# A change to a kernel

A Trainium2 kernel in raw Bass. Each change is traced through the code before it is run; then its result is given, and at the end why.

## The inputs

From the reference program:

~~~python
D_MODEL = 1024
BATCH = 1
SEQ = 256
DEPTH = 2
HEAD_DIM = 64
ROPE_DIM = HEAD_DIM // 4
ROPE_THETA = 500000.0
N_FOX_HEADS = 8
N_DSA_HEADS = 8
N_MOBA_HEADS = D_MODEL // HEAD_DIM
DSA_KV_RANK = 128
DSA_NOPE_DIM = HEAD_DIM - ROPE_DIM
DSA_V_DIM = HEAD_DIM
N_IDX_HEADS = 4
IDX_DIM = 64
DSA_TOPK_MAX = 256
MOBA_BLOCK = 256
MOBA_TOPB_MAX = 3
D_FF = 2816
CONV_WIDTH = 3
Q_BLOCK = 128
MOBA_Q_CHUNK = 16
EPS = 1e-6
N_EVEN = (DEPTH + 1) // 2
N_ODD = DEPTH // 2
FOX_WIDTH = N_FOX_HEADS * HEAD_DIM
DSA_WIDTH = N_DSA_HEADS * HEAD_DIM
EVEN_SIZES = (FOX_WIDTH, FOX_WIDTH, FOX_WIDTH, N_FOX_HEADS, DSA_WIDTH, DSA_KV_RANK, ROPE_DIM,
              N_IDX_HEADS * IDX_DIM, IDX_DIM, N_IDX_HEADS)
EVEN_IN_DIM = sum(EVEN_SIZES)
ODD_IN_DIM = 3 * N_MOBA_HEADS * HEAD_DIM
DEPTH_2 = 1
CHUNK = 64
QBLK = 128
P_DIM = 256
MLA_HEADS = 8
Q_LORA = 256
KV_LORA = 128
NOPE_D = 64
ROPE_D = 32
V_D = 64
ROPE_THETA_2 = 10000.0
ML_HEADS = 4
ML_HD = 128
ML_W = ML_HEADS * ML_HD
CONV_K = 4
def setup_inputs(seed=0):
    out = dict(first_inputs(seed))
    for name, value in second_inputs(seed + 1).items():
        if name != "x":
            out[name + "_2"] = value
    return out
def setup_inputs(seed=0):
    import zlib
    import numpy as np
    out = dict(_drawn_inputs(seed))
    spreads = {}
    factors = {'g_ckv': 4.686,
     'conv_b': 3.63,
     'q_norm_g_2': 3.416,
     'kv_norm_g_2': 2.883,
     'b_igate_2': 200.0,
     'b_router_group_2': 38.053,
     'b_router_expert_2': 15.023,
     'norm_ple_g_2': 68.219,
     'conv_b_2': 4.767,
     'mh_norm_g_2': 3.902,
     'ml_skip_2': 6.017,
     'norm_ffn_g_2': 3.465}
    for name, (base, spread) in spreads.items():
        noise = np.random.default_rng([zlib.crc32(name.encode()), seed]).standard_normal(out[name].shape)
        drawn = base * np.exp(spread * noise) if base else spread * noise
        out[name] = __import__('jax').numpy.asarray(drawn.astype(out[name].dtype))
    for name, factor in factors.items():
        out[name] = (out[name] * factor).astype(out[name].dtype)
    return out
~~~

## The kernel

This version passes the check below. Parts that the changes do not touch are left out, as marked.

~~~python
from contextlib import ExitStack
from itertools import chain
import numpy as np
import concourse.bass as bass
from concourse import mybir
ALU = mybir.AluOpType
ACT = mybir.ActivationFunctionType
F32 = mybir.dt.float32
F32R = mybir.dt.float32r
I32 = mybir.dt.int32
AX = mybir.AxisListType.X
P = 128
S = 256
# ... lines 14 to 55 left out
class Waits:
    def __init__(self, e):
        self.e, self.seen = e, {}
    def wait_ge(self, sem, value):
        if self.seen.get(sem.name, 0) < value:
# ... lines 61 to 69 left out
def build(nc, A, out):
    with ExitStack() as ctx:
        def sb(name, shape, dt=F32):
            return ctx.enter_context(nc.sbuf_tensor(name, shape, dt))
        def sem(name):
            return ctx.enter_context(nc.semaphore(name))
        bank = [ctx.enter_context(nc.psum_tensor(f"ps{i}", [P, 512], F32)) for i in range(8)]
        full = [sem(f"full{i}") for i in range(8)]
# ... lines 78 to 81 left out
        xs = sb("xs", [P, 2, DM])
        mix = xs
# ... lines 84 to 120 left out
        def opened(*shapes):
            room = ExitStack()
            stages[0] += 1
            return [room] + [room.enter_context(nc.sbuf_tensor(f"{n}_{stages[0]}", sh, dt)) for n, sh, dt in shapes]
        HH = (("hh", [P, 8, S], F32R), ("hl", [P, 8, S], F32R))
        QK = (("qT", [P, 8, S], F32), ("kT", [P, 8, S], F32))
        MH = (("mh", [P, 8, S], F32R), ("ml", [P, 8, S], F32R))
        W2 = (("wh", [P, 3, 1024], F32R), ("wl", [P, 3, 1024], F32R))
        PR = (("smb", [P, 3, 384], F32), ("pb", [P, 3, 384], F32), ("ptb", [P, 3, 384], F32))
        BIG = ("big", [P, 2, 3072], F32)
        SA = ("sA", [P, 2, 2048], F32)
        MBS = ("mb", [P, 2112], F32)
        wroom, wh, wl = opened(*W2)
        r1, big1, sA1, mb1, smb1, pb1, ptb1, tops = opened(BIG, SA, MBS, *PR, ("top", [P, 768], F32))
# ... lines 135 to 142 left out
        r1, big2, sA2, smb2, pb2, ptb2, qT2, kT2 = opened(BIG, ("sA", [P, 2, 1024], F32), *PR, *QK)
# ... lines 144 to 242 left out
        before = {}
# ... lines 244 to 282 left out
        own_d, own_a, own_p = Own(sem("dve_own")), Own(sem("act_own")), Own(sem("pool_own"))
        later, col = [], {}
        def small(dst, src):
            later.append((dst, src))
# ... lines 287 to 328 left out
        turns, use = [0] * 8, {}
        rot = [0]
        def filled(q, *name):
            b, n = use[name]
            q.wait_ge(full[b], n + 1)
            return bank[b]
        def emptied(q, *name):
            b, n = use[name]
            q.wait_ge(drained[b], n + 1)
        def of(sems, *name):
            return sems[use[name][0]]
# ... lines 340 to 378 left out
        hm = mix[:, :, 512:1024].rearrange("p t (h d) -> p t h d", d=P)
# ... lines 380 to 408 left out
        head_at = {h if h < 8 else h + 2: h for h in range(16)}
        G = {"fox": range(0, 8), "dsa": range(8, 16), "moba0": range(16, 24), "moba1": range(24, 32)}
# ... lines 411 to 417 left out
        def tensor(e):
            q = Waits(e)
            used = Count(w_used)
            def claim(b, *name):
                n = turns[b]
                turns[b] += 1
                use[name] = (b, n)
                if n:
                    q.wait_ge(drained[b], n)
                return bank[b]
            rotation = [4, 5, 6, 7]
            def take(*name):
                rot[0] += 1
                return claim(rotation[rot[0] % len(rotation)], *name)
            def mm(o, l, r, start, stop):
                return e.matmul(o, l, r, start=start, stop=stop)
            def tr(o, i):
                n = i.shape[0]
                return e.transpose(o, i, cst[0:n, C_ID:C_ID + n])
            def to_T(name, srcs):
                for i in range(0, len(srcs), 2):
                    b = take(name, i // 2)
                    part = srcs[i:i + 2]
                    M = part[0](0).shape[1]
                    for j, f in enumerate(part):
                        for t in range(2):
                            w = tr(b[0:M, j * S + t * P:j * S + (t + 1) * P], f(t))
                    w.then_inc(of(full, name, i // 2), 1)
            def norm_T(name, ready):
                for i in range(4):
                    for t in range(2):
                        ready(t, i // 2)
                    b = claim(i, name, i) if name in ("fn0", "fn1") else take(name, i)
                    for j in range(4):
                        k, t = 2 * i + j // 2, j % 2
                        w = tr(b[:, j * P:(j + 1) * P], x[:, t, k * P:(k + 1) * P])
# ... lines 454 to 466 left out
            def tok_steps(name, norm, c0, width, hh, hl, h2, l2, banks2):
                for c in range(4):
                    wh_, wl_ = weights(c0 + c, h2, l2, 2)
                    emptied(q, norm, c)
                    for kc in range(2):
                        k = 2 * c + kc
                        for t in range(2):
                            tk = slice(t * P, (t + 1) * P)
                            b = claim(banks2[t], name, t) if k == 0 else bank[banks2[t]]
# ... lines 476 to 485 left out
                    else:
                        chunk_done[c0 + c] = (of(full, name, 1), use[name, 1][1] + 1)
# ... lines 488 to 492 left out
            def gemm_fm(name, norm, c0, hh, hl, h2, l2, banks4, after=None):
                for c in range(4):
                    wh_, wl_ = weights(c0 + c, h2, l2, 2)
                    emptied(q, norm, c)
                    for kc in range(2):
                        k = 2 * c + kc
                        for m in range(4):
                            b = claim(banks4[m], name, m) if k == 0 else bank[banks4[m]]
# ... lines 501 to 509 left out
                    else:
                        chunk_done[c0 + c] = (of(full, name, 3), use[name, 3][1] + 1)
                    if after:
                        after()
            def out_steps(name, c0, ks, K, xh_, xl_, ready):
                for k in ks:
                    wh_, wl_ = weights(c0 + k, wh, wl)
                    ready(k)
                    for t in range(2):
# ... lines 519 to 522 left out
                        for a, v, n in terms:
                            first = a is xh_ and v is wh_
                            b = claim(2 * t + n, name, t, n) if k == 0 and first else bank[2 * t + n]
                            w = mm(b[:, :], a[:, k, tk], v[:, n * 512:(n + 1) * 512],
                                   k == 0 and first, k == K - 1 and a is xl_)
                            if k == K - 1 and a is xl_:
# ... lines 529 to 534 left out
                    else:
                        chunk_done[c0 + k] = (of(full, name, 1, 1), use[name, 1, 1][1] + 1)
# ... lines 537 to 540 left out
            def probs_T(g, pb):
# ... lines 542 to 545 left out
                b = take("pt", g)
                for c in range(3):
                    w = tr(b[:, c * P:(c + 1) * P], pb[:, g % 3, c * P:(c + 1) * P])
                w.then_inc(of(full, "pt", g), 1)
            def score_T(name, qf, kf):
                def f(h):
                    b = take("s", G[name][h])
# ... lines 553 to 555 left out
            def value_T(name, nh, dv, vals, bt, ptb):
                def f(h):
# ... lines 558 to 561 left out
                    w0 = mm(bank[bt[0]][:, c], ptb[:, g % 3, 0:P], vals(h, 0), True, True)
                    mm(bank[bt[1]][:, c], ptb[:, g % 3, P:2 * P], vals(h, 0), True, False)
                    w1 = mm(bank[bt[1]][:, c], ptb[:, g % 3, 2 * P:3 * P], vals(h, 1), False, True)
                    if h == nh - 1:
                        w0.then_inc(of(full, name, 0), 1)
                        w1.then_inc(of(full, name, 1), 1)
                        head_done[g] = (of(full, name, 1), use[name, 1][1] + 1)
# ... lines 569 to 572 left out
            def cumsum(name, v, n):
                b = take(name)
# ... lines 575 to 578 left out
            def side0():
# ... lines 580 to 582 left out
                for tile, n in enumerate(CVN):
                    b = take("cv", tile)
                    tr(b[:, 0:n], cvr[0:n, tile, :]).then_inc(of(full, "cv", tile), 1)
                q.wait_ge(s_posr, 1)
                b = take("pos")
                tr(b[:, 0:4], posr[:, :]).then_inc(of(full, "pos"), 1)
# ... lines 589 to 591 left out
                to_T("iqT", [lambda t, h=h: prj[:, t, 2200 + 64 * h:2264 + 64 * h] for h in range(4)])
                to_T("ikT", [lambda t: prj[:, t, 2456:2520]])
# ... lines 594 to 597 left out
                def index(t):
                    kw = P if t == 0 else S
                    for g in range(2):
                        b = take("idx", t, g)
# ... lines 602 to 607 left out
                to_T("krT", [lambda t: prj[:, t, 2184:2200]])
# ... lines 609 to 611 left out
                to_T("cT", [lambda t: ckn[:, t, :]])
# ... lines 613 to 619 left out
                for i in range(2):
                    b = take("dkT", i)
# ... lines 622 to 628 left out
                for t in range(2):
                    b = take("dv", t)
                    mm(b[:, :], cT[:, t * P:(t + 1) * P], uku[:, 384:896], True, True).then_inc(of(full, "dv", t), 1)
                    yield
                unit_done[u_uku] = (of(full, "dv", 1), use["dv", 1][1] + 1)
                q.wait_ge(s_cl, CLATE)
                to_T("pp", [lambda t, k=k: pp[:, t, k * P:(k + 1) * P] for k in range(2)])
            q.wait_ge(s_c0, 32)
            b = take("cv0")
            tr(b[:, 0:8], cvr[0:8, 0, :]).then_inc(of(full, "cv0"), 1)
            norm_T("an0", lambda t, n: q.wait_ge((s_x0, s_x1)[t], 16))
            side = side0()
            def even(i, banks2):
                return tok_steps(("even", i), "an0", c_even[i], EVEN[i], hh1, hl1, wh, wl, banks2)
            for i in range(3):
                for n, _ in enumerate(even(i, (2 * (i % 2), 2 * (i % 2) + 1))):
                    if n % 2:
                        next(side, None)
            proj = chain(even(3, (2, 3)), even(4, (6, 7)))
            next(proj)
            for i in (1, 2):
                emptied(q, ("even", i), 0)
                emptied(q, ("even", i), 1)
            emptied(q, "cum0")
            to_T("fqT", [lambda t, h=h: qa[:, t, h, :] for h in range(8)])
            next(proj)
            to_T("fkT", [lambda t, h=h: ka[:, t, h, :] for h in range(8)])
            next(proj)
            for n in ("fqT", "fkT"):
                for i in range(4):
                    emptied(q, n, i)
            half = [slice(64 * (h % 2), 64 * (h % 2) + 64) for h in range(8)]
            score = [score_T("fox", lambda h: fqT[0:66, h // 4, h % 4, :], lambda h: fkT[0:66, h, :]),
                     score_T("dsa", lambda h: dqT[half[h], h // 2, :], lambda h: dkT[half[h], h // 2, :])]
# ... lines 663 to 671 stand in the diff
            outp = iter(())
            for i in range(21):
                if i == 10:
                    for n in ("dqT", "dkT"):
                        emptied(q, n, 0)
                        emptied(q, n, 1)
                h = head_at.get(i)
                if h is not None:
                    score[h // 8](h % 8)
                next(proj, None)
                h = head_at.get(i - 2)
                if h is not None:
                    probs_T(h, pb1)
                if i < 5:
                    next(proj, None)
                if 14 <= i < 20:
                    next(outp)
                h = head_at.get(i - 3)
                if h is not None:
                    emptied(q, "pt", h)
                    if h == 0:
                        emptied(q, ("even", 3), 0)
                        emptied(q, ("even", 3), 1)
                    if h == 8:
                        emptied(q, "dv", 0)
                        emptied(q, "dv", 1)
# ... lines 698 to 705 stand in the diff
                    for _ in side:
                        pass
# ... lines 708 to 714 stand in the diff
            mixT(0, 1, "dsa")
            for _ in outp:
                pass
            for _ in out_steps((0, "out"), c_oute, range(4, 8), 8, mh1, ml1, mixed(0)):
                pass
            def ffn(l):
                norm_T(f"fn{l}", added((l, "out")))
                def scales():
                    yield
                    yield
                    row_scale(claim(0, "rb", f"fn{l}"), f"fn{l}", l + 1)
                    yield
                side = scales()
                for s in range(11):
                    gemm_fm(("ff", l, s), f"fn{l}", c_ffn[l] + 4 * s, hhf, hlf, wh, wl,
                            (0, 1, 2, 3) if s % 2 else (4, 5, 6, 7), lambda: next(side, None))
                out_proj(("ffo", l), c_ffn[l] + 44, 22, ffh, ffl, lambda k: q.wait_ge(s_ff, 11 * l + k // 2 + 1))
            ffn(0)
            norm_T("an1", added(("ffo", 0)))
            def odd(i, banks2):
                return tok_steps(("odd", i), "an1", c_odd[i], 512, hh2, hl2, wh, wl, banks2)
            def moba_T(g, j):
                c0 = 512 * g + 1024 * j
                q.wait_ge(s_ropep, 4 + 2 * g + j)
                to_T((("mqT", "mkT")[j], g), [lambda t, h=h: big2[:, t, c0 + h * P:c0 + (h + 1) * P] for h in range(4)])
            def moba_in(g):
                for n in ("mqT", "mkT"):
                    emptied(q, (n, g), 0)
                    emptied(q, (n, g), 1)
# ... lines 744 to 747 left out
            proj = chain(odd(3, (2, 3)), odd(4, (6, 7)), odd(5, (2, 3)))
            next(proj)
            moba_in(0)
            score = [score_T(f"moba{g}", lambda h, g=g: qT2[half[h], 4 * g + h // 2, :],
                             lambda h, g=g: kT2[half[h], 4 * g + h // 2, :]) for g in range(2)]
            value = [value_T(f"moba{g}", 8, 64, lambda h, t, g=g: big2[:, t, 2048 + 512 * g + h * 64:2112 + 512 * g + h * 64],
                             (6 * g, 6 * g + 1), ptb2) for g in range(2)]
            rotation[:] = [4, 5]
            outp = iter(())
            for i in range(21):
                if i == 10:
                    moba_in(1)
                h = head_at.get(i)
                if h is not None:
                    score[h // 8](h % 8)
                next(proj, None)
                h = head_at.get(i - 2)
                if h is not None:
                    probs_T(16 + h, pb2)
                if i < 10:
                    next(proj, None)
                if 14 <= i < 20:
                    next(outp)
                h = head_at.get(i - 3)
                if h is not None:
                    emptied(q, "pt", 16 + h)
                    if h % 8 == 0:
                        emptied(q, ("odd", 3 * (h // 8) + 2), 0)
                        emptied(q, ("odd", 3 * (h // 8) + 2), 1)
                    value[h // 8](h % 8)
# ... lines 778 to 784 stand in the diff
            mixT(1, 1, "moba1")
            for _ in outp:
                pass
            for _ in out_steps((1, "out"), c_outo, range(4, 8), 8, mh2, ml2, mixed(1)):
                pass
            ffn(1)
            norm_T("nm2", added(("ffo", 1)))
            gemm_tok("pj", "nm2", c_in2[0], 424, hh3, hl3, wh, wl, (0, 1))
            def side2():
                row_scale(take("rb", "nm2"), "nm2", 3)
                yield
                q.wait_ge(s_cqn, 1)
                for g in range(2):
                    b = take("cqT", g)
                    for j in range(2 if g == 0 else 1):
                        c = 2 * g + j
                        for t in range(2):
                            w = tr(b[:, j * S + t * P:j * S + (t + 1) * P], pj[:, t, c * P:(c + 1) * P])
                    w.then_inc(of(full, "cqT", g), 1)
                q.wait_ge(s_ropep, 8)
                b = take("krT2")
                for t in range(2):
                    w = mm(b[64:96, t * P:(t + 1) * P], pj[:, t, 384:416], cst[:, C_ID:C_ID + P], True, True)
                w.then_inc(of(full, "krT2"), 1)
                yield
                uq = unit_in(q, u_uq)[:, 0:1536].rearrange("p (k n) -> p k n", k=2)
                emptied(q, "cqT", 0)
                emptied(q, "cqT", 1)
                for t in range(2):
                    for g in range(2):
                        b = take("q2", t, g)
# ... lines 816 to 819 left out
                unit_done[u_uq] = (of(full, "q2", 1, 1), use["q2", 1, 1][1] + 1)
            side = side2()
            gemm_fm("xm", "nm2", c_in2[1], hh3, hl3, wh, wl, (0, 1, 2, 3), lambda: next(side, None))
            for _ in side:
                pass
            ukv = unit_in(q, u_ukv)
            for i in range(4):
                b = take("kT2", i)
# ... lines 828 to 831 left out
            for t in range(2):
                b = take("v2", t)
                mm(b[:, :], cqT[:, 2, t * P:(t + 1) * P], ukv[:, 0:1024].rearrange("p (h d) -> p h d", d=P)[:, :, 64:128],
                   True, True).then_inc(of(full, "v2", t), 1)
            unit_done[u_ukv] = (of(full, "v2", 1), use["v2", 1][1] + 1)
# ... lines 837 to 841 left out
            for t in range(2):
                b = take("mv", t)
# ... lines 844 to 848 left out
            to_T("q2T", [lambda t, h=h: q2[:, t, h, :] for h in range(8)])
            q.wait_ge(s_ab, 1)
            for c in range(2):
                for g in range(2):
                    b = take("abT", c, g)
                    for j in range(4):
                        h, t = 2 * g + j // 2, j % 2
                        w = tr(b[0:2, j * P:(j + 1) * P], ab[:, t, h, 2 * c:2 * c + 2])
                    w.then_inc(of(full, "abT", c, g), 1)
            q.wait_ge(s_xc, 2)
            for h in range(4):
                b = take("mqk", h)
# ... lines 861 to 863 left out
            unit_done[u_um] = (of(full, "mqk", 3), use["mqk", 3][1] + 1)
            def z_pieces():
                for m in range(4):
                    wh_, wl_ = weights(c_in2[2] + m, wh, wl, 8)
                    for k in range(8):
                        o = (claim(0, "z", m) if k == 0 else bank[0])[:, 0:S]
# ... lines 870 to 872 left out
                        if k == 7:
                            w.then_inc(of(full, "z", m), 1)
                            chunk_done[c_in2[2] + m] = (of(full, "z", m), use["z", m][1] + 1)
                        if k % 4 == 3:
                            yield
            def score_ml(h):
                b, b2 = take("sd", h), claim(1, "s", G["ml"][h])
# ... lines 880 to 885 left out
            value = {"mla": value_T("mla", 8, 64, lambda h, t: v2[:, t, h, :], (6, 7), ptb3),
                     "ml": value_T("ml", 4, P, lambda h, t: mix[:, t, 512 + h * P:512 + (h + 1) * P], (2, 3), ptb3)}
# ... lines 888 to 892 left out
            rotation[:] = [4, 5]
# ... lines 894 to 913 left out
            rotation[:] = [4, 5, 6, 7]
            mixT(2, 0, "mla")
# ... lines 916 to 918 left out
            for g in range(2):
                b = take("hmT", g)
                for j in range(4):
                    h, t = 2 * g + j // 2, j % 2
                    w = tr(b[:, j * P:(j + 1) * P], mix[:, t, 512 + h * P:512 + (h + 1) * P])
# ... lines 924 to 930 left out
            b = take("route")
# ... lines 932 to 944 left out
            unit_done[u_ple] = (of(full, "ple", 1, 1), use["ple", 1, 1][1] + 1)
            q.wait_ge(s_msk, 1)
            b = take("rank")
# ... lines 948 to 952 left out
            def gather(g, part):
                if part == 0 and g % 2 == 0:
                    q.wait_ge(s_sel, g // 2 + 1)
                for m in range(2 * part, 2 * part + 2):
                    b = take("xg", g, m)
# ... lines 958 to 962 left out
            def slot_rows(g):
                b, b2 = take("ScT", g), take("wsl", g)
                for j in range(4):
                    i, t = 2 * g + j // 2, j % 2
                    w = tr(b[:, j * P:(j + 1) * P], slots_of(i, t).bitcast(F32))
# ... lines 968 to 973 left out
            def gate_up(i):
                b = take("gu", i)
# ... lines 976 to 992 left out
                unit_done[u] = (of(full, "gu", i), use["gu", i][1] + 1)
            gu = Count(sem("gate_up_used"))
            def act_T(i):
                b = take("aT", i)
                emptied(q, "gu", i)
                for m in range(2):
                    w = tr(b[:, m * P:(m + 1) * P], fa[:, i % 2, m * P:(m + 1) * P])
                w.then_inc(of(full, "aT", i), 1)
            def down(i):
                emptied(q, "aT", i)
                for n in range(2):
                    b = take("dn", i, n)
# ... lines 1005 to 1013 left out
                for h in range(2):
                    unit_done[u_dn[2 * i + h]] = (of(full, "dn", i, 1), use["dn", i, 1][1] + 1)
            ysc = Count(s_ys)
            def scatter(i):
                emptied(q, "ScT", i // 2)
                for n in range(2):
                    emptied(q, "dn", i, n)
                    for t in range(2):
                        b = claim(2 * t + n, "moe", t, n) if i == 0 else bank[2 * t + n]
                        for v in (ysh, ysl):
                            w = mm(b[:, :], ScT[:, i % 4, t * P:(t + 1) * P], v[:, i % 2, n * 512:(n + 1) * 512],
                                   i == 0 and v is ysh, i == 15 and v is ysl)
# ... lines 1026 to 1063 left out
        def scalar(e):
# ... lines 1065 to 1070 left out
            def split_hi(upto, h2):
                while hi[0] < upto:
                    c = hi[0]
                    u, half, n, _ = chunks[c]
                    src = unit_in(q, u)[:, half * n:(half + 1) * n]
                    if c >= 3:
                        q.wait_ge(*chunk_done[c - 3])
                    copy(h2[:, c % 3, 0:n], src).then_inc(w_hi, 1)
# ... lines 1079 to 1089 left out
            def norm_T(name, hh, c0=None, h2=None):
                if c0 is not None and name != "an0":
                    split_hi(c0 + 1, h2)
                emptied(q, *(("cv0",) if name == "an0" else ("cv", 0)))
                for i in range(4):
                    if c0 is None and i % 2 == 0:
                        continue
                    b = filled(q, name, i)
                    for j in range(2):
# ... lines 1099 to 1101 left out
                        if c0 is not None:
# ... lines 1103 to 1107 left out
                if c0 is not None:
# ... lines 1109 to 1117 left out
            def mix_hi(layer, g, mh):
                b = filled(q, (layer, "mixT", g), 0)
                copy(mh[:, 4 * g:4 * g + 2, :].rearrange("p k s -> p (k s)"), b[:, :]).then_inc(s_mhi, 1)
            def evac_P(g, ptb):
                b = filled(q, "pt", g)
                if g >= 3:
                    q.wait_ge(*head_done[g - 3])
                copy(ptb[:, g % 3, :], b[:, 0:384]).then_inc(of(drained, "pt", g), 1)
# ... lines 1126 to 1185 left out
                        w = act(big1[:, t, 2048:2524], b[:, 0:476], ACT.Copy, scale=r)
                    elif i < 3:
                        w = act((qa, ka)[i - 1][:, t, :, 0:64], b[:, :].rearrange("p (h d) -> p h d", d=64), ACT.Copy, scale=r)
                    elif i == 3:
                        w = act(big1[:, t, 1024:1536], b[:, :], ACT.Copy, scale=r)
                    else:
                        w = act(big1[:, t, 1544:2048], b[:, 0:504], ACT.Copy, scale=r)
                    w.then_inc(of(drained, ("even", i), t), 1)
            def ahead(c0, n):
                for c in range(n):
                    split_hi(c0 + c + 3, wh)
                    yield
                    yield
            norm_T("an0", hh1, 0, wh)
            roots("an0", 2, [x[:, t, :] for t in range(2)], xs)
            side = side0()
            for i in range(3):
                for c in range(4):
                    split_hi(c_even[i] + c + 3, wh)
                    next(side, None)
                even_evac(i)
            proj = ahead(c_even[3], 8)
            next(proj)
            for i in (1, 3):
                evac(flat(fqT[0:66, i // 2, 2:4, :]), "fqT", i, rows=66)
            next(proj)
            for i in (1, 3):
                filled(q, "fkT", i // 3 * 3)
                evac(flat(fkT[0:66, 2 * i:2 * i + 2, :]), "fkT", i, rows=66)
# ... lines 1215 to 1227 stand in the diff
                    next(proj, None)
                if 14 <= i < 20:
                    next(outp)
                if i < 9:
                    next(side, None)
                if i == 9:
                    for _ in side:
                        pass
                    for j in range(2):
                        evac(flat(dqT[:, 2 * j:2 * j + 2, :]), "dqT", j)
                if i == 12:
                    mix_hi(0, 0, mh1)
                    outp = ahead(c_oute, 4)
            next(outp)
            mix_hi(0, 1, mh1)
            for _ in outp:
                pass
            for k in range(4, 8):
                split_hi(c_oute + k + 3, wh)
            def ffn(l):
                c0 = c_ffn[l]
                emptied(q, "cv", 1 + l)
                norm_T(f"fn{l}", hhf, c0, wh)
                roots(f"fn{l}", 2, [x[:, t, :] for t in range(2)], xs)
                def conv(s):
                    for m in range(2):
                        emptied(q, ("ff", l, s), m)
                        act(fa[:, m, :], gq[:, m, :], ACT.Identity, scale=gain(f"cw{l}", 44 + 2 * s + m),
                            bias=gain(f"cb{l}", 2 * s + m)).then_inc(s_cva, 1)
# ... lines 1257 to 1260 left out
                            emptied(q, ("ff", l, s - 1), 2 + m)
                        act(fs[:, m, :], fa[:, m, :], ACT.Silu).then_inc(s_sil, 1)
                def split(s):
                    for m in range(2):
                        emptied(q, ("ff", l, s), 2 + m)
                    copy(ffh[:, 2 * s:2 * s + 2, :], ft[:, :, :]).then_inc(s_ffh, 1)
                for s in range(12):
                    for c in range(4):
                        if s == 0 and c == 3:
                            evac(rb, "rb", f"fn{l}", cols=S)
                        split_hi(c0 + 4 * s + c + 3, wh)
                        if s and c != 2:
                            (conv, gate, None, split)[c](s - 1)
                for j in range(18):
                    split_hi(c0 + 4 * 12 + j + 3, wh)
            warm()
            ffn(0)
            warm()
            norm_T("an1", hh2, c_odd[0], wh)
            roots("an1", 2, [x[:, t, :] for t in range(2)], xs)
            q.wait_ge(s_rstd, RV["an1"])
            def moba_T(g, j):
                evac(flat((qT2, kT2)[j][:, 4 * g + 2:4 * g + 4, :]), (("mqT", "mkT")[j], g), 1)
            for i in range(3):
                for c in range(4):
                    split_hi(c_odd[i] + c + 3, wh)
                    if i == 2 and c in (1, 3):
                        moba_T(0, c // 2)
                tok_evac(("odd", i), big2[:, 1, ODD[i]:ODD[i] + 512], "an1")
            proj = ahead(c_odd[3], 12)
# ... lines 1291 to 1303 stand in the diff
                if i < 10:
                    next(proj, None)
                if 14 <= i < 20:
                    next(outp)
                if i in (8, 9):
                    moba_T(1, i - 8)
                if i == 12:
                    mix_hi(1, 0, mh2)
                    outp = ahead(c_outo, 4)
            next(outp)
            mix_hi(1, 1, mh2)
            for _ in outp:
                pass
            for k in range(4, 8):
                split_hi(c_outo + k + 3, wh)
            warm()
            ffn(1)
            warm()
            norm_T("nm2", hh3, c_in2[0], wh)
            junk = big3[:, 2048:6144].rearrange("p (a n) -> p a n", a=4)
            act(junk[:, 0, :], x[:, 0, :], ACT.Square, accum_out=st[:, 0:1]).then_inc(s_sq, 1)
            split_hi(c_in2[0] + 4, wh)
            act(junk[:, 1, :], x[:, 1, :], ACT.Square, accum_out=st[:, 1:2]).then_inc(s_sq, 1)
            q.wait_ge(s_y0, 1)
            act(junk[:, 2, :], xs[:, 0, :], ACT.Square, accum_out=st[:, 2:3]).then_inc(s_sq, 1)
            q.wait_ge(s_var, RV["nm2"])
            act(st[:, 16:20], st[:, 8:12], ACT.Sqrt).then_inc(s_std, 1)
            q.wait_ge(s_rstd, RV["nm2"])
            for c in range(4):
# ... lines 1333 to 1353 left out
            side = side2()
            next(side)
            for c in range(4):
                split_hi(c_in2[1] + c + 3, wh)
                next(side, None)
            for _ in side:
# ... lines 1360 to 1374 left out
            for t in range(2):
                evac(mix[:, t, 512:1024], "mv", t)
# ... lines 1377 to 1386 left out
            for i in range(15):
# ... lines 1388 to 1400 left out
                if 2 <= i < 14:
                    evac_P(32 + i - 2, ptb3)
# ... lines 1403 to 1520 left out
        def vector(e):
# ... lines 1522 to 1527 left out
            def ts(o, i, s1, s2, o1, o2=None):
                own.hold(q)
                if o2 is None:
# ... lines 1531 to 1563 left out
            def norm_T(name, hh, hl=None, c0=None, h2=None, l2=None):
                if hl is not None and name != "an0":
                    split_lo(c0 + 1, h2, l2)
                for i in range(4):
                    if hl is None and i % 2:
                        continue
                    b = filled(q, name, i)
                    for j in range(2):
                        k = 2 * i + j
                        src = b[:, j * S:(j + 1) * S]
                        gg = gmid[:, k:k + 1] if name == "nm2" else gain(name, k)
                        if hl is None:
                            w = ts(hh[:, k, :], src, gg, None, ALU.mult)
                        else:
                            q.wait_ge(s_hh, hsplit[name] + 2 * i + 2)
                            w = stt(hl[:, k, :], src, gg, hh[:, k, :].bitcast(F32), ALU.mult, ALU.subtract)
# ... lines 1580 to 1583 left out
                if hl is not None:
# ... lines 1585 to 1624 left out
            def evac_P(g, ptb):
                b = filled(q, "pt", g)
                if g >= 3:
                    q.wait_ge(*head_done[g - 3])
                cp(ptb[:, g % 3, :], b[:, 0:384]).then_inc(of(drained, "pt", g), 1)
# ... lines 1630 to 1638 left out
            def finish(name, nh, dst, at=0):
                q.wait_ge(s_p, SP[G[name][-1]])
                own.inc(rcp(rsi[:, :, at:at + nh], rs[:, :, at:at + nh]))
                for t in range(2):
                    b = filled(q, name, t)
                    tt(dst(t).rearrange("p (h d) -> p h d", h=nh), b[:, :].rearrange("p (h d) -> p h d", h=nh),
                       rsi[:, t, at:at + nh].unsqueeze(2).to_broadcast([P, nh, 512 // nh]),
                       ALU.mult).then_inc(of(drained, name, t), 1)
            def mix_lo(layer, g, mh, ml, nhi):
                for i in range(2):
                    b = filled(q, (layer, "mixT", g), i)
# ... lines 1650 to 1654 left out
                    tt(ml[:, k2_, :].rearrange("p k s -> p (k s)"), b[:, :],
                       mh[:, k2_, :].rearrange("p k s -> p (k s)").bitcast(F32),
                       ALU.subtract).then_inc(of(drained, (layer, "mixT", g), i), 1)
# ... lines 1658 to 1761 left out
            def top64(t):
                o0, kw = (0, P) if t == 0 else (P, S)
                s_, w_ = sc[:, o0:o0 + kw], wkb[:, o0:o0 + kw]
                src = s_
                for rnd in range(8):
                    own.hold(q)
                    own.inc(e.max(tmp8, src))
                    if rnd < 7:
                        own.hold(q)
                        own.inc(e.match_replace(w_, tmp8, src, LOW))
                    src = w_
# ... lines 1773 to 1783 left out
                own.inc(tt(eq, eq, cm, ALU.mult))
                own.inc(tt(gt, gt, eq, ALU.add))
                own.inc(ts(dsam[:, o0:o0 + kw], gt, -1.0, 1.0e30, ALU.add, ALU.mult))
                yield
            def ahead(c0, n):
                for c in range(n):
                    split_lo(c0 + c + 3, wh, wl)
                    yield
                    yield
            side = side0()
            for i in range(3):
                for c in range(4):
                    split_lo(c_even[i] + c + 3, wh, wl)
                    next(side, None)
            proj = ahead(c_even[3], 8)
            next(proj)
            for i in (0, 2):
                evac(fqT[0:66, i // 2, 0:2, :].rearrange("p h s -> p (h s)"), "fqT", i, rows=66)
            next(proj)
            for i in (0, 2):
                filled(q, "fkT", i // 2 * 3)
                evac(fkT[0:66, 2 * i:2 * i + 2, :].rearrange("p h s -> p (h s)"), "fkT", i, rows=66)
            next(proj)
            outp = iter(())
            for i in range(21):
                if i == 10:
                    for _ in side:
                        pass
                    q.wait_ge(s_mask, 1)
# ... lines 1813 to 1836 stand in the diff
            for k in range(4, 8):
                split_lo(c_oute + k + 3, wh, wl)
            add_x((0, "out"))
            def ffn(l):
                c0 = c_ffn[l]
                norm_T(f"fn{l}", hhf, hlf, c0, wh, wl)
                diagonal(f"fn{l}")
                def conv(s):
                    f0 = 11 * l + s
                    emptied(q, "rb", f"fn{l}")
                    for m in range(2):
                        b = filled(q, ("ff", l, s), m)
                        if s:
                            q.wait_ge(s_cva, 2 * f0)
                        w = tt(gq[:, m, :], b[:, 0:S], rb, ALU.mult)
                        w.then_inc(of(drained, ("ff", l, s), m), 1)
                    for m in range(2):
                        f, a = 2 * s + m, fa[:, m, :]
                        emptied(q, ("ff", l, s), m)
                        q.wait_ge(s_cva, 2 * f0 + m + 1)
                        own.inc(stt(a[:, 1:S], gq[:, m, 0:S - 1], gain(f"cw{l}", 22 + f), a[:, 1:S], ALU.mult, ALU.add))
                        stt(a[:, 2:S], gq[:, m, 0:S - 2], gain(f"cw{l}", f), a[:, 2:S],
                            ALU.mult, ALU.add).then_inc(s_cvd, 1)
                def gate(s):
                    for m in range(2):
                        b = filled(q, ("ff", l, s), 2 + m)
                        q.wait_ge(s_silr, 2 * (11 * l + s) + m + 1)
                        tt(ft[:, m, :], b[:, 0:S], fs[:, m, :], ALU.mult).then_inc(of(drained, ("ff", l, s), 2 + m), 1)
                def split(s):
                    q.wait_ge(s_ffh, 11 * l + s + 1)
                    tt(ffl[:, 2 * s:2 * s + 2, :], ft[:, :, :], ffh[:, 2 * s:2 * s + 2, :].bitcast(F32),
                       ALU.subtract).then_inc(s_ff, 1)
                for s in range(12):
                    for c in range(4):
                        split_lo(c0 + 4 * s + c + 3, wh, wl)
                        if s and c != 1:
                            (conv, None, gate, split)[c](s - 1)
                for j in range(18):
                    split_lo(c0 + 4 * 12 + j + 3, wh, wl)
                add_x(("ffo", l))
            ffn(0)
            norm_T("an1", hh2, hl2, c_odd[0], wh, wl)
            def moba_T(g, j):
                evac((qT2, kT2)[j][:, 4 * g:4 * g + 2, :].rearrange("p h s -> p (h s)"), (("mqT", "mkT")[j], g), 0)
            for i in range(3):
                for c in range(4):
                    split_lo(c_odd[i] + c + 3, wh, wl)
                    if i == 2 and c in (1, 3):
                        moba_T(0, c // 2)
                tok_evac(("odd", i), big2[:, 0, ODD[i]:ODD[i] + 512], "an1")
            proj = ahead(c_odd[3], 12)
            next(proj)
            outp = iter(())
            for i in range(21):
# ... lines 1891 to 1896 stand in the diff
                    evac_P(16 + h, ptb2)
                if i in (3, 7, 12):
                    n = (i + 9) // 4
                    tok_evac(("odd", n), big2[:, 0, ODD[n]:ODD[n] + 512], "an1")
                if i < 10:
                    next(proj, None)
                if 14 <= i < 20:
# ... lines 1904 to 1918 stand in the diff
            for k in range(4, 8):
                split_lo(c_outo + k + 3, wh, wl)
            add_x((1, "out"))
            ffn(1)
            q.wait_ge(s_cl, CLATE)
            norm_T("nm2", hh3, hl3, c_in2[0], wh, wl)
            tt(xs[:, 0, :], x[:, 0, :], gfin[:, 0, :], ALU.mult).then_inc(s_y0, 1)
            split_lo(c_in2[0] + 4, wh, wl)
            q.wait_ge(s_y1, 1)
            own.inc(ttr(big3[:, 5120:6144], xs[:, 1, :], xs[:, 1, :], ALU.mult, ALU.add, 0.0, st[:, 3:4]))
            q.wait_ge(s_sq, SQ["nm2"])
            own.inc(ts(st[:, 8:10], st[:, 0:2], 1.0 / DM, EPS, ALU.mult, ALU.add))
            own.inc(ts(st[:, 10:12], st[:, 2:4], 1.0 / DM, None, ALU.mult))
            stt(st[:, 10:12], st[:, 8:10], EPS, st[:, 10:12], ALU.mult, ALU.add).then_inc(s_var, 1)
            q.wait_ge(s_std, RV["nm2"])
            rcp(rin[:, 8:12], st[:, 16:20]).then_inc(s_rstd, 1)
            q.wait_ge(s_rstd, RV["nm2"])
            diagonal("nm2")
            own.inc(e.memset(xmT[:, :, 0:3], 0.0))
            own.inc(e.memset(ab, 1.0))
            for c in range(4):
                split_lo(c_in2[0] + c + 3, wh, wl)
            tok_evac("pj", pj[:, 0, :], "nm2", 424)
            def side2():
                emptied(q, "pj", 0)
                emptied(q, "pj", 1)
                for t in range(2):
                    own.inc(ttr(c_n[:, 0:256], pj[:, t, 0:256], pj[:, t, 0:256], ALU.mult, ALU.add, 0.0, st[:, t:t + 1]))
                    own.inc(ttr(c_n[:, 0:128], pj[:, t, 256:384], pj[:, t, 256:384], ALU.mult, ALU.add, 0.0,
# ... lines 1948 to 1964 left out
            side = side2()
            next(side)
            for c in range(4):
                split_lo(c_in2[1] + c + 3, wh, wl)
                next(side, None)
            for _ in side:
# ... lines 1971 to 2064 left out
            finish("mla", 8, lambda t: mix[:, t, 0:512])
# ... lines 2066 to 2290 left out
        def sync(e):
# ... lines 2292 to 2295 left out
            for u, (_, parts) in enumerate(units):
# ... lines 2297 to 2303 left out
                elif before[u] is not None:
# ... lines 2305 to 2309 left out
                for view, src in parts:
                    e.dma_start(view(slot[k]), src).then_inc(loaded[k], 16)
                if u == 1:
                    for dst, src in later[:n_early]:
                        e.dma_start(dst, src).then_inc(s_c, 16)
                if u == NU - 1:
                    for dst, src in later[n_early:]:
                        e.dma_start(dst, src).then_inc(s_cl, 16)
# ... lines 2318 to 2333 left out
        def general(e, who):
            with e.If(asked[who] > 0):
                b, n = use["moe", 1, 1]
# ... lines 2337 to 2339 left out
        def general_pe(e):
            for i in range(4):
                for j in range(4):
                    k, t = 2 * i + j // 2, j % 2
                    w = e.transpose(bank[4 + i][:, j * P:(j + 1) * P], xs[:, t, k * P:(k + 1) * P], ID)
                w.then_inc(g_pe, 1)
            e.wait_ge(g_act, 4)
            for n in range(32):
                if n:
                    e.wait_ge(g_dve, 6 * n)
                for m in range(2):
                    for g in range(2):
                        e.wait_ge(g_w[g], 16 * (n + 1))
                        v = wb[g].rearrange("p (k n) -> p k n", k=8)
                        for k in range(8):
                            w = e.matmul(bank[4 + m][:, g * S:(g + 1) * S], v[:, k, m * P:(m + 1) * P], hT[:, k, :],
# ... lines 2356 to 2360 left out
                for t in range(2):
                    for h in range(2):
                        for k in range(2):
                            w = e.matmul(bank[2 * t + h][:, :], fa[:, k, t * P:(t + 1) * P], vd[:, k, h * 512:(h + 1) * 512],
                                         start=(k == 0), stop=(k == 1))
                        w.then_inc(g_pe, 1)
        def general_act(e):
            for i in range(4):
                e.wait_ge(g_pe, i + 1)
                for j in range(2):
                    w = e.activation(hT[:, 2 * i + j, :], bank[4 + i][:, j * S:(j + 1) * S], ACT.Copy,
                                     scale=gain("nf2", 2 * i + j))
                w.then_inc(g_act, 1)
            for n in range(32):
                if n:
                    e.wait_ge(g_dve, 6 * n)
                for m in range(2):
                    e.wait_ge(g_pe, 4 + 8 * n + 2 * m + 2)
                    e.activation(fs[:, m, :], bank[4 + m][:, 0:S], ACT.Silu).then_inc(g_act, 1)
        def general_dve(e):
            for n in range(32):
                for m in range(2):
                    e.wait_ge(g_act, 4 + 2 * n + m + 1)
                    e.tensor_tensor(fa[:, m, :], bank[4 + m][:, S:2 * S], fs[:, m, :], ALU.mult).then_inc(g_dve, 1)
                for t in range(2):
                    for h in range(2):
                        o = x[:, t, h * 512:(h + 1) * 512]
                        e.wait_ge(g_pe, 4 + 8 * n + 4 + 2 * t + h + 1)
                        e.scalar_tensor_tensor(out=o, in0=bank[2 * t + h][:, :], scalar=wres[:, t, n:n + 1], in1=o,
# ... lines 2390 to 2433 left out
~~~

## The check

Each version is built for the chip and then run in the instruction-level simulator with its race detector on. The run must end, and the outputs must be finite and agree with the reference within bounds. A version can fail by a data race, a semaphore race, a deadlock, NaN or inf, wrong values, a read of memory that it has not written, or a refusal by the build. The simulator fills memory that was never written with NaN and refuses most reads of bytes that still belong to an earlier tile. The race detector takes semaphore waits and drains, with what follows from them, as order. Queue order serves between TensorE's matmuls and transposes, except in the row-tile case below; on another engine it does not order a compute instruction's write after an earlier compute instruction's read, whatever the distance. It also counts as data races, when nothing orders them, two engines on one PSUM bank and 32-partition quadrant, reads included; two matmuls from different row tiles of one tiling mode into one bank and quadrant; and two Pool instructions in which different Q7 cores both read or both write the same 16 partitions, the cores being counted from each operand's start partition. A wait on an engine's compute instruction covers its earlier compute instructions. Most reads of SBUF or PSUM bytes last written under another tensor's name are refused, padding included.

## Change 1, to the kernel above

~~~diff
--- before.py
+++ after.py
@@ -663,9 +663,18 @@
             value = [value_T("fox", 8, 64, lambda h, t: big1[:, t, 1024 + h * 64:1088 + h * 64], (0, 1), ptb1),
                      value_T("dsa", 8, 64, lambda h, t: dv[:, t, h * 64:h * 64 + 64], (6, 7), ptb1)]
             def mixT(layer, g, src):
-                emptied(q, src, 0)
-                emptied(q, src, 1)
-                to_T((layer, "mixT", g), [lambda t, k=k: mix[:, t, k * P:(k + 1) * P] for k in range(4 * g, 4 * g + 4)])
+                name = (layer, "mixT", g)
+                for t in range(2):
+                    emptied(q, src, t)
+                    for i in range(2):
+                        if t == 0:
+                            take(name, i)
+                        b = bank[use[name, i][0]]
+                        for j in range(2):
+                            k = 4 * g + 2 * i + j
+                            w = tr(b[:, j * S + t * P:j * S + (t + 1) * P], mix[:, t, k * P:(k + 1) * P])
+                        if t == 1:
+                            w.then_inc(of(full, name, i), 1)
             def mixed(layer):
                 return lambda k: emptied(q, (layer, "mixT", k // 4), k % 4 // 2)
             rotation[:] = [4, 5]
@@ -698,8 +707,6 @@
                     value[h // 8](h % 8)
                 if i == 3:
                     rotation[:] = [4, 5, 2, 3]
-                if i == 13:
-                    rotation[:] = [4, 5]
                 if i < 9:
                     next(side, None)
                 if i == 9:
@@ -708,7 +715,9 @@
                     q.wait_ge(s_ropep, 3)
                     to_T("dqT", [lambda t, g=g: prj[:, t, 1544 + g * P:1544 + (g + 1) * P] for g in range(4)])
                 if i == 12:
+                    rotation[:] = [0, 1]
                     mixT(0, 0, "fox")
+                    rotation[:] = [4, 5]
                     outp = out_steps((0, "out"), c_oute, range(4), 8, mh1, ml1, mixed(0))
             next(outp)
             rotation[:] = [4, 5, 6, 7]
@@ -778,7 +787,9 @@
                 if i in (8, 9):
                     moba_T(1, i - 8)
                 if i == 12:
+                    rotation[:] = [0, 1]
                     mixT(1, 0, "moba0")
+                    rotation[:] = [4, 5]
                     outp = out_steps((1, "out"), c_outo, range(4), 8, mh2, ml2, mixed(1))
             next(outp)
             rotation[:] = [4, 5, 6, 7]
@@ -1215,13 +1226,13 @@
             next(proj)
             outp = iter(())
             for i in range(21):
+                h = head_at.get(i - 2)
+                if h is not None:
+                    evac_P(h, ptb1)
                 h = head_at.get(i)
                 if h is not None:
                     probs(h, h, 0.125, smb1, pb1)
                 next(proj, None)
-                h = head_at.get(i - 2)
-                if h is not None:
-                    evac_P(h, ptb1)
                 if i in (2, 7):
                     even_evac(3 if i == 2 else 4)
                 if i < 5:
@@ -1291,13 +1302,13 @@
             next(proj)
             outp = iter(())
             for i in range(21):
+                h = head_at.get(i - 2)
+                if h is not None and h % 2:
+                    evac_P(16 + h, ptb2)
                 h = head_at.get(i)
                 if h is not None:
                     probs(16 + h, h, 0.125, smb2, pb2)
                 next(proj, None)
-                h = head_at.get(i - 2)
-                if h is not None and h % 2:
-                    evac_P(16 + h, ptb2)
                 if i in (3, 7, 12):
                     n = (i + 9) // 4
                     tok_evac(("odd", n), big2[:, 1, ODD[n]:ODD[n] + 512], "an1")
@@ -1813,24 +1824,25 @@
                 h = head_at.get(i)
                 if h is not None:
                     maxima(h, h, MA if h < 8 else dsam, 0.125, smb1)
+                if 3 <= i < 10:
+                    next(side, None)
+                if i == 11:
+                    finish("fox", 8, lambda t: mix[:, t, 0:512])
                 next(proj, None)
                 if i < 5:
                     next(proj, None)
                 if 14 <= i < 20:
                     next(outp)
-                if i < 10:
-                    next(side, None)
                 if i < 3:
                     next(side, None)
-                if i == 11:
-                    finish("fox", 8, lambda t: mix[:, t, 0:512])
+                    next(side, None)
                 if i == 12:
                     filled(q, ("even", 4), 1)
                     mix_lo(0, 0, mh1, ml1, 1)
                     outp = ahead(c_oute, 4)
-            next(outp)
             filled(q, "dsa", 1)
             finish("dsa", 8, lambda t: mix[:, t, 512:1024], 8)
+            next(outp)
             mix_lo(0, 1, mh1, ml1, 2)
             for _ in outp:
                 pass
@@ -1891,6 +1903,8 @@
                 h = head_at.get(i)
                 if h is not None:
                     maxima(16 + h, h, MA, 0.125, smb2)
+                if i == 11:
+                    finish("moba0", 8, lambda t: mix[:, t, 0:512])
                 next(proj, None)
                 h = head_at.get(i - 2)
                 if h is not None and h % 2 == 0:
@@ -1904,15 +1918,12 @@
                     next(outp)
                 if i in (8, 9):
                     moba_T(1, i - 8)
-                if i == 11:
-                    finish("moba0", 8, lambda t: mix[:, t, 0:512])
                 if i == 12:
                     filled(q, ("odd", 5), 1)
                     mix_lo(1, 0, mh2, ml2, 3)
                     outp = ahead(c_outo, 4)
+            finish("moba1", 8, lambda t: mix[:, t, 512:1024], 8)
             next(outp)
-            filled(q, "moba1", 1)
-            finish("moba1", 8, lambda t: mix[:, t, 512:1024], 8)
             mix_lo(1, 1, mh2, ml2, 4)
             for _ in outp:
                 pass
~~~

### Trace

1. The hunks, in order:
   - PE `mixT`: t becomes the outer loop. It waits `emptied(q, src, t)` per t and takes two banks while t is 0.
   - Fox/DSA loop on PE: the reset to `[4, 5]` at i==13 goes. At i==12 the rotation is `[0, 1]` around `mixT(0, 0, "fox")`, then `[4, 5]`.
   - MoBA loop on PE: the same `[0, 1]` bracket around `mixT(1, 0, "moba0")`.
   - ACT, both loops: `evac_P` of head i-2 moves ahead of `probs` and `next(proj)`.
   - DVE layer 0: for i in 3..9 `side` moves ahead of `next(proj)`; for i<3 both side steps stay behind it. `finish("fox")` moves earlier inside i==11, and `finish("dsa")` moves ahead of the seventh `next(outp)`.
   - DVE layer 1: `finish("moba0")` moves earlier inside i==11. `finish("moba1")` moves ahead of `next(outp)` and loses `filled(q, "moba1", 1)`.

2. Do the keys of the new `mixT` match its readers? The old `to_T` called `take(name, i // 2)` with i 0 and 2, giving `((layer,"mixT",g),0)` and `(...,1)`. The new code takes `(name, i)` for i 0 and 1, the same keys. Bank columns: i=0, j=1, t=1 writes 384:512 from mix block 4g+1, and the old text wrote that block there too. `full` is raised once per bank, on the t=1, j=1 transpose. TensorE matmuls complete in program order, as the Trainium skill's PSUM page says, so that increment covers the t=0 transposes. Layout and counts agree.

3. Is each mix read ordered after its write? `finish` writes `dst(t)` and raises `drained` for t. PE waits `emptied(q, src, 0)` before reading `mix[:, 0, ...]` and `emptied(q, src, 1)` before `mix[:, 1, ...]`. Each t has its own wait.

4. Bank 1 may be claimed while only fox t=0 is known to be drained. `rot` advances by one per take, so the two takes get 0 and 1 in some order. `claim` waits `drained[b] >= n`, so a take of bank 1 waits for fox t=1. DVE issues both `tt` in `finish` at i==11 and needs nothing from `mixT` for them, so neither a collision nor a cycle appears. For dsa, moba1 and mla, rotation `[4,5,6,7]` may pick 6 or 7 early; the same claim wait holds.

5. `out_steps` claims banks 0 to 3 at k==0, first at i==14. Banks 0 and 1 now hold mixT pieces. `drained` for them is raised by the `tt ... subtract` in `mix_lo`, issued by DVE at i==12 before its outp steps. ACT's `mix_hi` is also at i==12. For piece 0 the subtract reads `mh`, which ACT copied; the wait on `s_mhi` lies in left-out lines that the diff does not alter. In layer 0 banks 2 and 3 hold scores or pt, among others, up to i==12, in the MoBA loop odd(3) and odd(5), all drained by ACT and DVE steps up to 12. PE reaches the claim at 14, so it can be met.

6. Two-bank rotation from i==13 in layer 0: score(11) in X, pt(9) in Y; at 14, score(12) waits score(11) and pt(10) waits pt(9), evacuated in ACT's step 13+2-... The correct step comes next.

7. Correction: head 9 is scored at i=11 and transposed at i=13, and ACT's `evac_P(9)` is at its step 13. Thus pt(10) at PE step 14 waits only for ACT step 13. Last trip: i=17 scores head 15, i=19 transposes it, i=20 does `value`. Each claim depends on an earlier step.

8. Does ACT block itself by doing `evac_P(i-2)` first? PE's order is score(i), `next(proj)`, `probs_T(i-2)`. score(i) needs its bank free; under two banks the holder is score(i-1), drained by DVE's `maxima` at step i-1, or an earlier item. Could pt(i-2) land in the bank of score(i), freed only by DVE's `maxima(i)`? The two takes are consecutive, since no other take lies between them, and consecutive takes differ in any rotation of two or four. ACT can reach `probs(i)`.

9. Does PE's `next(proj)` need ACT's or DVE's split of the same step? PE's next number 2c+1 needs chunk c; `ahead` at its own number 2c+1 splits through c+2. With at most two nexts withheld, chunk c+1 is done. At moba i=7, next 17 claims banks 2 and 3 for odd(5); odd(3) was evacuated at i=3.

10. A three-engine cycle could take this form: PE's pt claim waits a side bank drained by DVE `side`, DVE sits in `split_lo` for ACT's split, and ACT sits in `evac_P`. For i 3..9 DVE runs `side` before `next(proj)`, which cuts it. At i=2 side steps stay behind. Each engine makes 12 side steps before the loop; by the end of step 1 PE has made 14 and DVE 16. Whether those DVE steps have drained PE's step-1 side item lies in the left-out side bodies. The printed counts put DVE two ahead, so no cycle is shown.

11. Buffer reuse: ACT `probs(i)` overwrites pb slot i%3, last read by `probs_T(i-3)`. ACT now has more `filled` waits ahead of that write. `evac_P(g)` overwrites ptb slot g%3 and waits `head_done[g-3]` itself. Nothing is loosened.

12. DVE at i==11: `finish("fox")` waits for PE value(7) at step 10. That needs dqT (ACT step 9) and dkT (ACT `side`, exhausted by ACT step 9). `finish("moba0")` needs moba_T(1) from steps 8 and 9 and pt(7), evacuated by ACT at step 9. All lie behind the waiting point.

13. `finish("dsa")` before the seventh outp: it needs value(15) at PE step 20. PE has made six outp nexts, reaching chunk 2; DVE's six nexts have split through +4. PE can arrive. The same count serves moba1.

14. The removed `filled(q, "moba1", 1)`: does `finish` still cover itself? It waits `s_p` before reading rs, and `filled(q, name, t)` before each bank read. `rsi[:, :, 8:16]` was last read by dsa's `finish`, whose `drained` PE waited before mixT, which DVE waited on in turn. mix columns 512:1024 were last read long before under the same chain. mixT(1,0) reads only 0:512. The removed wait guarded nothing else in the printed lines.

15. Forecast: no fault is established. The riskiest new access is the mixT write into banks 0 and 1 just after fox or moba0, closed by `q.wait_ge(drained[b], n)` in `claim`. The remaining doubt is a slot cycle at i=2 through the left-out side bodies; a pass is expected.

Verdict before the run: it passes the check (chance of passing: 80 in 100).

### Result

The version passed the check. It also gave the right result on a Trainium2 chip.

## Why change 1 passed

A near version failed with a data race:

~~~text
RaceCondition: Single-core race (core 0)
WRITE(xs) without proper synchronization with prior op READ(xs) which is PE instruction #511, but this WRITE is only synchronized with PE instructions through #510.
Prior Instruction I-694 :  PE Matmult out=[dt.float32@ps7_set+448:[[512, 128], [1, 64]]] in=[dt.float32@xs_set+960:[[2048, 128], [1, 64]], dt.float32@ptb_2_set+128:[[1152, 128], [1, 128]]] start_tensor_calc=True stop_tensor_calc=False tile_size=(128, 128) tile_position=(0, 0) 
[cut]
~~~

From that version to this one:

~~~diff
--- before.py
+++ after.py
@@ -1841,4 +1841,5 @@
                     mix_lo(0, 0, mh1, ml1, 1)
                     outp = ahead(c_oute, 4)
+            filled(q, "dsa", 1)
             finish("dsa", 8, lambda t: mix[:, t, 512:1024], 8)
             next(outp)
~~~

The place that could most easily break is `finish("dsa", ...)`. Its t=0 multiply writes `mix[:, 0, 512:1024]`, and `mix = xs`. The near version's message shows that the DSA values lie there too: the PE read at `xs_set+960` is 64 wide and equals 512 + 7·64, that is `dv[:, 0, 448:512]` for head 7. The definition of `dv` is left out.

PE #511 is the middle matmul in `value_T`, `mm(bank[bt[1]][:, c], ptb[:, g % 3, P:2 * P], vals(h, 0), True, False)`. It fits `ps7_set+448` and `ptb_2_set+128` (g=15, slot 0). The increment on `full` for t=0 sits on `w0`, one matmul earlier, #510. `finish` alone waits only for that before its t=0 write.

The near version lacks `filled(q, "dsa", 1)`, so the write is ordered only through #510. In this version that line waits for `w1`, which follows #511, before either write. The rule is the stated one: a wait on an engine's compute instruction covers its earlier compute instructions, not later ones.

The kernel before the change has the same line. The wait removed for moba1 is different: its values come from `big2`, while its `finish` writes `mix`.

The trace in hindsight. The forecast was right, but no step reached the main risk. Step 13 asked only whether value(15) can arrive before `finish("dsa")`. It never asked what the t=0 write overwrites, nor named the kept `filled(q, "dsa", 1)`. Step 3 covered PE's later reads of mix, not the earlier PE reads of values stored in `xs`. Step 14 treated the removed moba1 wait soundly, since those values are in `big2`.

Step 6 broke off, and step 7 completed it.

Steps 5 and 10 rested on left-out lines: the `s_mhi` wait and the side bodies. The pass settles step 10's doubt about a cycle at i=2, and the order in step 5 for the simulator's detector.

To carry over. When a final `filled` wait before a normalising write is moved or removed, check whether the destination also holds the matmul operands, and whether the remaining wait covers the last matmul reading them, not only the one that filled the bank being read.
